# A change to a kernel

A Trainium2 kernel in raw Bass. Each change is traced through the code before it is run; then its result is given, and at the end why.

## The inputs

From the reference program:

~~~python
D_MODEL = 2048
BATCH = 1
SEQ = 256
DEPTH = 1
HEAD_DIM = 128
N_HEADS_A = 8
N_HEADS_B = 8
D_A = N_HEADS_A * HEAD_DIM
D_B = N_HEADS_B * HEAD_DIM
D_MIX = D_A + D_B
IDX_HEADS = 16
IDX_DIM = 64
DSA_TOPK_MAX = 256
MOBA_BLOCK = 256
MOBA_TOPK_MAX = 3
DSA_Q_CHUNK = 64
MOBA_Q_CHUNK = 16
RMS_EPS = 1e-6
NEG_INF = -1e30
COL_WIDTHS = [D_A, D_A, D_A, D_A,
              IDX_HEADS * IDX_DIM, IDX_DIM, IDX_HEADS,
              D_B, D_B, D_B, D_B]
D_IN = sum(COL_WIDTHS)
COL_SPLITS = [int(s) for s in np.cumsum(COL_WIDTHS)[:-1]]
D_MIX_2 = D_MODEL
RWKV_HEAD = 64
RWKV_WIDTH = D_MIX_2 // 2
RWKV_HEADS = RWKV_WIDTH // RWKV_HEAD
DECAY_LORA = 64
AAA_LORA = 64
GATE_LORA = 160
GN_EPS = 64e-5
QK_NOPE = 128
QK_ROPE = 64
V_HEAD = 128
MLA_WIDTH = D_MIX_2 - RWKV_WIDTH
MLA_HEADS = MLA_WIDTH // V_HEAD
Q_LORA = 512
KV_LORA = 512
ROPE_THETA = 10000.0
Q_BLOCK = 128
D_FF = 5632
CONV_W = 3
NORM_EPS = 1e-6
NEG_INF_2 = -1e30
D_IN_2 = sum(IN_SPLITS)
def setup_inputs(seed=0):
    out = dict(first_inputs(seed))
    for name, value in second_inputs(seed + 1).items():
        if name != "x":
            out[name + "_2"] = value
    return out
def setup_inputs(seed=0):
    import zlib
    import numpy as np
    out = dict(_drawn_inputs(seed))
    spreads = {}
    factors = {'b_ada': 5.589,
     'g_norm': 4.218,
     'q_norm_a': 8.0,
     'k_norm_a': 8.0,
     'k_norm_idx': 5.782,
     'q_norm_b': 8.0,
     'k_norm_b': 8.0,
     'rwkv_w2_2': 64.0,
     'rwkv_k_k_2': 27.481,
     'rwkv_gn_w_2': 16.184,
     'rwkv_gn_b_2': 45.61,
     'mla_q_norm_g_2': 8.0,
     'mla_kv_norm_g_2': 5.574,
     'ffn_conv_b_2': 27.61,
     'rwkv_k_a_2': 5.085,
     'rwkv_r_k_2': 3.729,
     'ffn_norm_g_2': 7.636}
    for name, (base, spread) in spreads.items():
        noise = np.random.default_rng([zlib.crc32(name.encode()), seed]).standard_normal(out[name].shape)
        drawn = base * np.exp(spread * noise) if base else spread * noise
        out[name] = jnp.asarray(drawn.astype(out[name].dtype))
    for name, factor in factors.items():
        out[name] = (out[name] * factor).astype(out[name].dtype)
    return out
~~~

## The kernel

This version passes the check below. Parts that the changes do not touch are left out, as marked.

~~~python
from contextlib import ExitStack
import numpy as np
import concourse.bass as bass
from concourse import mybir
F32 = mybir.dt.float32
F32R = mybir.dt.float32r
I32 = mybir.dt.int32
ALU = mybir.AluOpType
ACT = mybir.ActivationFunctionType
AX_X = mybir.AxisListType.X
ds = bass.ds
P = 128
L = 256
TT = L // P
D = 2048
KT = D // P
DH = 128
HEADS = 8
D_A = HEADS * DH
IDX_HEADS, IDX_DIM, TOPK = 16, 64, 64
IDX_COL = 4 * D_A
KW_COL = IDX_COL + IDX_HEADS * IDX_DIM
KW = IDX_DIM + IDX_HEADS
B_COL = KW_COL + KW
# ... lines 25 to 27 left out
NSLOT = 4
PK = 4
PIECES = KT // PK
CH = 512
RW = 1024
NP_ = 8
N = 64
C = 64
# ... lines 36 to 41 left out
ROPE = 64
# ... lines 43 to 66 left out
        self.eng, self.sem, self.n, self.i, self.per = eng, sem, 0, None, 0
# ... lines 68 to 75 left out
    def link(self, ins):
        self.mark(ins)
        self.wait()
# ... lines 79 to 85 left out
        self.sem, self.names, self.at = sem, names, 0
# ... lines 87 to 92 left out
def build(nc, a, out):
    ctx = ExitStack()
    with ctx:
        def sb(name, *shape, dt=F32):
            return ctx.enter_context(nc.sbuf_tensor(name, [P, *shape], dt))
        def sem(name):
            return ctx.enter_context(nc.semaphore(name))
        BANK = [ctx.enter_context(nc.psum_tensor(f"bank{i}", [P, 512], F32)) for i in range(8)]
# ... lines 101 to 104 left out
        X = sb("X", 0, TT, D)
        WR = sb("WR", 4096, NSLOT, PK * CH)
        WL = sb("WL", 4096, NSLOT, PK * CH, dt=F32R)
        WH = sb("WH", 12288, 2, PK * CH, dt=F32R)
        HX = sb("HX", 16384, 2, KT, L, dt=F32R)
        HH, HL = HX[:, 0], HX[:, 1]
        CW = sb("CW", 16384, KT, 32)
        YR = sb("YR", 20480, 8, L)
        cols = sb("cols", 24576, 4 * P)
        ident = sb("ident", 25088, P)
        level0T = sb("level0T", 25216, P)[:]
        small = sb("small", 25344, 512)
# ... lines 117 to 125 left out
        def at(off, *shape):
            n = int(np.prod(shape))
            assert off + n <= ARENA, (off, n)
            v = arena[:, off:off + n]
            used[0] = off + n
            if len(shape) == 1:
                return v
            names = "abcd"[:len(shape)]
            return v.rearrange(f"p ({' '.join(names)}) -> p {' '.join(names)}",
                               **{m: s for m, s in zip(names[1:], shape[1:])})
        def col(name, j=0, n=1):
            g, row, _ = VEC[name]
            return cols[:, g * P + row + j:g * P + row + j + n]
        mod = small[:, 0:48]
        cs = small[:, 48:64]
        gs = small[:, 64:80]
        qgain = small[:, 80:84]
        ss = small[:, 84:86]
# ... lines 144 to 149 left out
        hrstd = small[:, 216:232]
        top8 = small[:, 232:248].rearrange("p (t e) -> p t e", t=TT)
        cnt = small[:, 248:250]
        need = small[:, 250:252]
        kss = small[:, 252:254]
        krstd = small[:, 254:256]
        V1 = at(0, 2, TT, D_A)
# ... lines 157 to 163 stand in the diff
        QI = at(19968, 8, L)
        S_sb = at(16896, 2, SPAN)
        Pr = at(17664, 2, SPAN)
        PTs = at(18432, 2, SPAN)
        KI = at(22016, TT, KW)
        KIT = at(23200, L)
        KIX = at(22176, TT, 2, P)
        KB = at(22688, 2, L)
        relu = at(23200, 2, CH)
# ... lines 173 to 184 stand in the diff
        RKV = at(0, 24, L)
        HWA, HG0, HG1 = (at(6144 + 256 * i, L) for i in range(3))
# ... lines 187 to 189 left out
        CQ = at(9472, 4, LORA)
        YM = at(9472, TT, 1024)
        KPE = at(11520, TT, ROPE)
        CT = at(11648, 8, L)
        QN = at(13696, HEADS, L)
        KN = at(15744, HEADS, L)
# ... lines 196 to 227 left out
        Zi = [[at(22528 + 512 * par + 256 * s_, 4, N) for s_ in range(2)] for par in range(2)]
        Vp = [[at(15360 + 512 * par + 256 * s_, 4, N) for s_ in range(2)] for par in range(2)]
        Xi, T2, P1, Us = ([at(16384 + 512 * i + 256 * s_, 4, N) for s_ in range(2)] for i in range(4))
        LM = [[at(18432 + 1280 * s_ + 256 * i, 4, N) for i in range(5)] for s_ in range(2)]
        ST = [at(20992 + 256 * s_, 4, N) for s_ in range(2)]
        RK = WR[:, 2, :].rearrange("p (f n) -> p f n", f=8)
        level = [masks[:, N * i:N * (i + 1)] for i in range(6)]
        block_tmp = level0T
        low_block, fold_tmp = masks[:, 768:896].rearrange("p (two n) -> p two n", two=2), masks[:, 896:960]
        upto_diag, below = low_block[:, 0, :], low_block[:, 1, :]
# ... lines 238 to 241 left out
        end_s = small[:, 264:296].rearrange("p (f c) -> p f c", c=NCH)
        mid_s = small[:, 296:328].rearrange("p (f c) -> p f c", c=NCH)
# ... lines 244 to 260 left out
        piece_in = [sem(f"piece_in{s}") for s in range(NSLOT)]
        piece_done = sem("piece_done")
        lo_ready_dve = sem("lo_ready_dve")
        half_done = sem("half_done")
        act_took, dve_took = sem("act_took"), sem("dve_took")
        x_in, params_in = sem("x_in"), sem("params_in")
        rows_clear, consts_set = sem("rows_clear"), sem("consts_set")
# ... lines 268 to 273 stand in the diff
        xT_ready, xT_taken = sem("xT_ready"), sem("xT_taken")
        kiT_taken, ki_ready = sem("kiT_taken"), sem("ki_ready")
        ki_var, ki_rstd, kix_ready, kixT_ready, kb_ready = map(sem, ["ki_var", "ki_rstd", "kix_ready", "kixT_ready", "kb_ready"])
# ... lines 277 to 283 left out
        row_took, bgate_in, c_in, cT_ready, x_scaled = map(sem, ["row_took", "bgate_in", "c_in", "cT_ready", "x_scaled"])
        x_updated = sem("x_updated")
        stored = sem("stored")
        hi_ready, lo_ready, ht_ready, a_ready, c_wide = map(
            sem, ["hi_ready", "lo_ready", "ht_ready", "a_ready", "c_wide"])
# ... lines 289 to 343 left out
        def attention_act(act, heads, base, S_sb, Pr, PTs, beside=lambda h: None):
            def exps(h):
# ... lines 346 to 348 left out
                for t, (c0, w) in enumerate(((0, P), (P, L))):
                    act.activation(Pr[:, h % 2, c0:c0 + w], S_sb[:, h % 2, c0:c0 + w], ACT.Exp,
                                   bias=nmax[:, 2 * h + t:2 * h + t + 1],
                                   accum_out=rowsum[:, 2 * h + t:2 * h + t + 1]).then_inc(probs_ready, 1)
            def turn(h):
# ... lines 354 to 356 left out
                act.activation(PTs[:, h % 2, :], BANK[2 + h % 2][:, 0:SPAN], ACT.Copy).then_inc(probsT_taken, 1)
# ... lines 358 to 364 left out
        def attention_dve(dve, own, heads, base, bias, coef, emit, S_sb, beside=lambda h: None):
# ... lines 366 to 391 left out
        PARAM_DMAS = len(PARAMS) + 1 + 3 + 1
# ... lines 393 to 402 stand in the diff
        n_c = n_wag + PIECES
        n_rkv = n_c + 3 * PIECES
        n_low = n_rkv + 6 * PIECES
        n_uq = n_low + 2
        n_ukv = n_uq + 4
        n_g2 = n_ukv + 4
        n_wo2 = n_g2 + 2
# ... lines 410 to 422 stand in the diff
            if n_wag <= n < n_wag + PIECES:
# ... lines 424 to 430 stand in the diff
        WO2_ORDER = [(c, q) for qs in ((2, 3), (0, 1)) for c in (0, 1) for q in qs] + [
# ... lines 432 to 436 left out
        def lows_before(n):
            split = [m for m in range(n) if not whole(m)]
            both = sum(shared(m) for m in split)
            return 2 * len(split) - both, both
        def low_part(eng, n, s, more, ready):
            w = (s, width_of(n), tiles_of(n))
            eng.wait_ge(hi_ready, more * 2 + (2 * nth(n) + s + 1))
            eng.tensor_tensor(half(WL, n % NSLOT, *w), half(WR, n % NSLOT, *w), half(WH, nth(n) % 2, *w),
                              ALU.subtract).then_inc(ready, 1)
# ... lines 446 to 461 left out
        def view(tensor, at_slot, width, k=PK):
            return tensor[:, at_slot, :].rearrange("p (k n) -> p k n", k=k)[:, :, 0:width]
# ... lines 464 to 466 left out
        def _(sp):
            def load(n, src, width, k=PK, shift=0):
                if n >= NSLOT or not isinstance(shift, int):
                    sp.wait_ge(piece_done, shift + (n - NSLOT + 1))
                sp.dma_start(view(WR, n % NSLOT, width, k), src).then_inc(piece_in[n % NSLOT], 16)
            def chunk(n, w, c0, width, shift=0):
                for q in range(PIECES):
                    src = w[q * PK * P:(q + 1) * PK * P, ds(c0, width)]
                    load(n + q, src.rearrange("(k p) n -> p k n", p=P), width, shift=shift)
            w_ada, w_in, w_out = a["w_ada"][0], a["w_in"][0], a["w_out"][0]
            def ada_row(n, k, c0):
# ... lines 478 to 485 stand in the diff
                v = a[name]
# ... lines 487 to 489 left out
                if name == "rwkv_mu_2":
                    for r0, rn, c0, w in ((0, 26, 0, P), (26, 1, 26 * P, 32)):
                        sp.dma_start(rows[row + r0:row + r0 + rn, g, 0:w],
                                      v[c0:c0 + rn * w].rearrange("(a n) -> a n", a=rn)).then_inc(params_in, 16)
                else:
                    sp.dma_start(rows[row:row + r, g, :], v.rearrange("(a n) -> a n", n=P)).then_inc(params_in, 16)
            for tap in range(3):
                g, row, r = VEC[f"conv{tap}"]
# ... lines 498 to 512 stand in the diff
                chunk(n_wo, w_out, i * CH, CH, shift=i * PIECES)
            w_in2, w_uq, w_ukv = a["w_in_2"][0], a["mla_w_uq_2"][0], a["mla_w_ukv_2"][0]
            chunk(n_wag, w_in2, WAG_COL, 3 * P)
            for j in range(3):
                chunk(n_c + PIECES * j, w_in2, CQ_COL + sum(C_WIDTH[:j]), C_WIDTH[j])
            with sp.Fori(0, 6) as i:
                chunk(n_rkv, w_in2, i * CH, CH, shift=i * PIECES)
            def low_rank(n, name, p0, r0, r):
                sp.wait_ge(piece_done, n - NSLOT + 1)
                sp.dma_start(WR[p0:p0 + r, n % NSLOT, 0:RW], a[name][0, r0:r0 + r, :]).then_inc(piece_in[n % NSLOT], 16)
            low_rank(n_low, "rwkv_w2_2", 0, 0, 64)
            low_rank(n_low + 1, "rwkv_a2_2", 64, 0, 64)
            for n, w, width in ((n_uq, w_uq, 2 * (DH + ROPE)), (n_ukv, w_ukv, 4 * DH)):
                for j in range(4):
                    load(n + j, w[:, j * width:(j + 1) * width].rearrange("(k p) n -> p k n", p=P), width)
            low_rank(n_g2, "rwkv_g2_2", 0, 0, P)
            low_rank(n_g2 + 1, "rwkv_g2_2", 0, P, 32)
            for m, (c, q) in enumerate(WO2_ORDER):
                if m == 1:
                    sp.wait_ge(bonus_ready, 4)
                elif m == 2:
                    sp.wait_ge(y_sum, 1)
                src = a["w_out_2"][0][q * PK * P:(q + 1) * PK * P, c * CH:(c + 1) * CH]
                load(n_wo2 + m, src.rearrange("(k p) n -> p k n", p=P), CH)
            with sp.Fori(0, FF // CH) as i:
                for j, w in enumerate(("ffn_w_gate_2", "ffn_w_up_2")):
                    chunk(n_gu + PIECES * j, a[w][0], i * CH, CH, shift=i * (2 * PIECES))
            wd = a["ffn_w_down_2"][0]
            with sp.Fori(0, FT // PK) as i:
                for c in range(4):
                    src = wd[ds(i * (PK * P), PK * P), c * CH:(c + 1) * CH]
                    load(n_dn + c, src.rearrange("(k p) n -> p k n", p=P), CH, shift=i * PIECES)
            for s in range(2):
                for t in range(TT):
                    sp.wait_ge(fin_ready, TT * s + t + 1)
                    o = slice(s * D // 2, (s + 1) * D // 2)
                    sp.dma_start(out[0, t * P:(t + 1) * P, o], XN3[:, t, o]).then_inc(stored, 16)
            sp.wait_ge(stored, 16 * 2 * TT)
        @block.gpsimd
        def _(pool):
# ... lines 553 to 570 left out
            pool.memset(KIX[:, :, :, :], 0.0).then_inc(consts_set, 1)
            def low(n, more=0):
                for s in range(1 if shared(n) else 2):
                    low_part(pool, n, s, more, lo_ready)
            def lows(first, end):
# ... lines 576 to 583 stand in the diff
            lows(n_rkv, n_low)
            own.link(pool.memset(I2, 0.0))
# ... lines 586 to 596 left out
            pool.wait_ge(piece_done, n_low)
# ... lines 598 to 606 left out
            pool.memset(small[:, 507:508], 0.0).then_inc(k_mod, 1)
            pool.wait_ge(piece_done, n_g2)
            own.mark(pool.tensor_tensor(RK, R_, K_, ALU.mult))
            own.wait()
            pool.memset(small[:, 501:502], 0.0).then_inc(rk_raw, 1)
# ... lines 612 to 615 left out
            pool.wait_ge(piece_done, n_g2)
# ... lines 617 to 671 left out
        def _(pe):
            def split(n, k, more=0, pk=PK):
                by_pool, by_dve = lows_before(n)
                if k == pk // 2 and shared(n):
                    pe.wait_ge(lo_ready_dve, more + (by_dve + 1))
                elif k % (pk // 2) == 0:
                    pe.wait_ge(lo_ready, more * (1 if shared(n) else 2) + (by_pool + k // (pk // 2) + 1))
            def done(k, last, pk=PK):
                if k == pk // 2 - 1:
                    last.then_inc(half_done, 1)
                elif k == pk - 1:
                    last.then_inc(piece_done, 1)
            def arrived(n):
                pe.wait_ge(piece_in[n % NSLOT], 16 * (n // NSLOT + 1))
            def product(out, stat, mov, start, stop):
                pe.matmul(out, stat[0], mov[0], start=start, stop=False, skip_group_check=True)
                pe.matmul(out, stat[0], mov[1], start=False, stop=False, skip_group_check=True)
                return pe.matmul(out, stat[1], mov[0], start=False, stop=stop, skip_group_check=True)
            def tok_chunk(n, pair, width, more=0, begin=lambda kk: None, rot=0):
                for q in range(PIECES):
                    wh, wl = view(WH, nth(n + q) % 2, width), view(WL, (n + q) % NSLOT, width)
                    for k in range(PK):
                        kk = q * PK + k
# ... lines 695 to 701 left out
            def feat_chunk(n, pair, width, more=0, begin=lambda kk: None, pk=PK):
                for q in range(KT // pk):
                    wh, wl = view(WH, nth(n + q) % 2, width, pk), view(WL, (n + q) % NSLOT, width, pk)
                    for k in range(pk):
                        kk = q * pk + k
                        begin(kk)
                        split(n + q, k, more, pk)
                        for f in range(width // P):
                            o = slice(f * P, (f + 1) * P)
                            last = product(BANK[2 * pair + f // 2][:, (f % 2) * L:(f % 2 + 1) * L],
                                           (wh[:, k, o], wl[:, k, o]), (HH[:, kk, :], HL[:, kk, :]),
                                           kk == 0 and f % 2 == 0, kk == KT - 1)
                        done(k, last, pk)
            def wide_chunk(n, first, width, more=0, begin=lambda kk: None):
                for q in range(PIECES):
                    wh, wl = view(WH, nth(n + q) % 2, width), view(WL, (n + q) % NSLOT, width)
                    for k in range(PK):
                        kk = q * PK + k
# ... lines 720 to 728 left out
                        done(k, last)
            def ada_piece(n, k, bank):
                arrived(n)
                for g in range(4):
                    o = slice(32 * g, 32 * g + 32)
# ... lines 734 to 745 stand in the diff
                    pe.wait_ge(xT_taken, 2 * (base + g - 1))
                for f in range(2):
                    for t in range(TT):
                        o = bank[:, f * L + t * P:f * L + (t + 1) * P]
                        x = src[:, t, (2 * g + f) * P:(2 * g + f + 1) * P]
# ... lines 751 to 756 left out
            def taken(ht, *turn):
                def begin(kk):
                    if kk % 2 == 0:
                        if turn and kk // 2 + 2 < 8:
                            turn[0](kk // 2 + 2)
                        pe.wait_ge(ht_ready, ht + kk // 2 + 1)
                return begin
            pe.wait_ge(consts_set, 1)
# ... lines 765 to 772 stand in the diff
            last.then_inc(colsT_ready, 1)
# ... lines 774 to 797 stand in the diff
                w = (t + 1) * P
# ... lines 799 to 802 left out
                pe.matmul(BANK[4 + t][:, 0:2 * w].rearrange("p (a n) -> p a n", a=2), QI[:, j, t * P:(t + 1) * P], KB[:, :, 0:w],
                          start=True, stop=True).then_inc(idx_ready, 1)
            def index_from(s):
                def begin(kk):
                    if kk % 2 == 1:
                        index_step(s + kk // 2)
# ... lines 809 to 814 stand in the diff
                    tok_chunk(n_br + PIECES * j, (j + 1) % 2, CH, more=b * (8 * PIECES),
                              **(dict(begin=index_from(8 * (j - 5))) if b == 0 and j in (5, 6) else {}))
# ... lines 817 to 826 left out
            pe.wait_ge(c_wide, 2)
            pe.wait_ge(act_took, ACT_RKV)
# ... lines 829 to 838 left out
            def gate_chunk(g):
                o = slice(32 * g, 32 * g + 1)
                if g >= 2:
                    pe.wait_ge(gate_took, g - 1)
# ... lines 843 to 849 stand in the diff
                if c >= 2:
                    pe.wait_ge(x_updated, 2 * (c - 1))
                tok_chunk(n_wo + PIECES * c, c % 2, CH, **(dict(begin=taken(8, turn_y)) if c == 0 else {}))
# ... lines 853 to 860 left out
            for j in range(3):
                if j == 1:
                    pe.wait_ge(xT_taken, 2 * 24)
                elif j == 2:
                    pe.wait_ge(act_took, ACT_RKV + 2)
                tok_chunk(n_c + PIECES * j, 2 + (1 + j) % 2, C_WIDTH[j])
            def rkv_chunk(i, j):
# ... lines 868 to 871 left out
                else:
                    pe.wait_ge(act_took, ACT_RKV + 6)
# ... lines 874 to 881 left out
            pe.wait_ge(act_took, ACT_RKV + 6)
# ... lines 883 to 1130 left out
            def down(g, first, final, more=0):
                pe.wait_ge(a_ready, more + (g + 1))
                for c in range(4):
# ... lines 1134 to 1136 left out
                    wh, wl = view(WH, nth(n) % 2, CH), view(WL, n % NSLOT, CH)
# ... lines 1138 to 1151 left out
        def _(act):
            own = Chain(act, act_chain_s)
            act.dma_start(c_rows[0:KT, :], a["c"][0].rearrange("(a n) -> a n", n=P)).then_inc(c_in, 16)
            for t in range(TT):
                act.dma_start(X[:, t, :], a["x"][0, t * P:(t + 1) * P, :]).then_inc(x_in, 16)
            def high(n, more=0, first=lambda s: None):
                for s in range(2):
                    first(s)
                    if s == 0:
                        act.wait_ge(piece_in[n % NSLOT], more * (16 // NSLOT) + 16 * (n // NSLOT + 1))
                    if nth(n) >= 2 or not isinstance(more, int):
                        if s == 0:
                            act.wait_ge(half_done, more + (nth(n) - 1))
                        else:
                            act.wait_ge(piece_done, more + (SPLIT[nth(n) - 2] + 1))
                    w = (s, width_of(n), tiles_of(n))
                    act.activation(half(WH, nth(n) % 2, *w), half(WR, n % NSLOT, *w), ACT.Copy).then_inc(hi_ready, 1)
            def rest_then_next(n, more=0, following=True, rest=True):
                for q in (2, 3, 4, 5)[0 if rest else 2:4 if following else 2]:
                    high(n + q, more)
            def sqrt_of(dst, src):
                return act.activation(dst, src, ACT.Sqrt)
            def read_chunk(n, pair, dsts, func=ACT.Copy, more=0, width=CH, parts=P):
                act.wait_ge(piece_done, more + (n + PIECES))
                for t, dst in enumerate(dsts):
                    act.activation(dst, BANK[2 * pair + t][0:parts, 0:width], func).then_inc(act_took, 1)
            act.wait_ge(cT_ready, 1)
# ... lines 1179 to 1196 stand in the diff
                    for f in range(2):
                        k = 2 * g + f
                        act.activation(dsts[k], BANK[4 + (base + g) % 2][:, f * L:(f + 1) * L], ACT.Copy,
                                       scale=gains[k] if gains else 1.0).then_inc(xT_taken, 1)
            def take_split(hf, groups, base, ht, n, gains=None, biases=None):
                for g in range(groups):
# ... lines 1203 to 1205 left out
                    if g >= 2:
                        act.wait_ge(ht_ready, ht + g - 1)
                    for f in range(2):
                        k = 2 * g + f
                        src = BANK[4 + (base + g) % 2][:, f * L:(f + 1) * L]
                        if biases:
                            ins = act.activation(hf[:, g % 2, f, :], src, ACT.Identity, bias=biases[k], scale=gains[k])
                        else:
# ... lines 1214 to 1241 stand in the diff
                act.wait_ge(idx_ready, s + 1)
                if s >= 2:
                    act.wait_ge(relu_used, s - 1)
                act.activation(relu[:, t, 0:w], BANK[4 + t][:, 0:w], ACT.Relu).then_inc(relu_ready, 1)
            for b in range(2):
                more = b * (8 * PIECES)
                for j in range(8):
# ... lines 1249 to 1261 stand in the diff
                        if j >= 2:
                            act.wait_ge(headT_ready, b * 4 + (j - 1))
                        read_chunk(n, pair, [stage[:, j % 2, t, :] for t in range(TT)], more=more)
                    elif j < 6:
                        read_chunk(n, pair, [V1[:, ds(b, 1), t, (j - 4) * CH:(j - 3) * CH].rearrange("p o n -> p (o n)")
# ... lines 1267 to 1270 left out
                    if 1 <= j <= 4:
                        c = j - 1
                        act.wait_ge(headT_ready, b * 4 + c + 1)
                        dst = QT if c < 2 else KTT
                        for g in range(2):
                            h = 4 * (c % 2) + 2 * g
                            act.activation(dst[:, ds(b, 1), h:h + 2, :].rearrange("p o a n -> p (o a n)"),
                                           BANK[4 + 2 * (c % 2) + g][:, :], ACT.Copy,
                                           scale=qgain[:, ds(b + (0 if c < 2 else 2), 1)]).then_inc(headT_taken, 1)
            act.wait_ge(piece_done, n_gate)
            act.dma_start(gate_row, a["b_ada"][0:1, 2 * D:3 * D].to_broadcast([P, D])).then_inc(bgate_in, 16)
            def gate_then_high(h):
                if h == 2 * HEADS - 1:
                    act.wait_ge(piece_done, n_gate + KT)
                    act.activation(gate_sum, BANK[0][:, :], ACT.Copy).then_inc(row_took, 1)
# ... lines 1286 to 1289 left out
            def squares(c, junk, base):
                for t in range(TT):
                    act.wait_ge(x_updated, base + 2 * c + t + 1)
                    act.activation(junk[:, t, c * CH:(c + 1) * CH], X[:, t, c * CH:(c + 1) * CH], ACT.Square,
                                   accum_out=sq4[:, 4 * t + c:4 * t + c + 1]).then_inc(ssq_ready, 1)
            def norm_act(q):
                act.wait_ge(var_ready, q + 1)
                sqrt_of(rstd, rstd).then_inc(rstd_ready, 1)
# ... lines 1298 to 1434 left out
            for g in range(4):
                act.wait_ge(y_normed, g + 1)
                for k in (2 * g, 2 * g + 1):
                    act.activation(YR[:, k, :], YR[:, k, :], ACT.Identity, bias=col("rwkv_gn_b_2", k),
                                   scale=col("rwkv_gn_w_2", k)).then_inc(y_scaled, 1)
# ... lines 1440 to 1447 left out
            act.dma_start(fg_row, a["final_norm_g_2"].rearrange("(o n) -> o n", o=1).to_broadcast([P, D])).then_inc(fg_in, 16)
# ... lines 1449 to 1466 left out
        def _(dve):
# ... lines 1468 to 1471 left out
            def norm_dve(q):
                if q:
                    dve.wait_ge(ssq_ready, 2 + 8 * q)
                    own.link(dve.tensor_reduce(ss, sq4.rearrange("p (t c) -> p t c", t=TT), AX_X, ALU.add))
                else:
                    dve.wait_ge(ssq_ready, 2)
                inverse_mean(rstd, ss, D).then_inc(var_ready, 1)
            def make_diag(q):
                dve.wait_ge(rstd_ready, q + 1)
                for t in range(TT):
                    dve.tensor_scalar(diag[:, t, :], ident[:], rstd[:, t:t + 1], None, ALU.mult).then_inc(xn_ready, 1)
            def ht_split(hf, groups, base, first):
                for g in range(groups):
                    k = slice(first + 2 * g, first + 2 * g + 2)
# ... lines 1486 to 1496 stand in the diff
            for g, r in enumerate(GROUP_ROWS):
                last = dve.tensor_copy(cols[:, g * P:g * P + r], BANK[6][:, g * P:g * P + r])
            last.then_inc(cols_ready, 1)
            dve.wait_ge(cols_ready, 1)
# ... lines 1501 to 1521 stand in the diff
                own.link(dve.tensor_reduce(kss[:, t:t + 1], square[:, t, 0:IDX_DIM], AX_X, ALU.add))
            inverse_mean(krstd, kss, IDX_DIM).then_inc(ki_var, 1)
            dve.wait_ge(ki_rstd, 1)
            dve.wait_ge(consts_set, CONSTS)
            for t in range(TT):
                for lo in range(2):
# ... lines 1528 to 1573 left out
            for b in range(2):
                for j in range(4):
# ... lines 1576 to 1578 left out
                    dve.wait_ge(act_took, b * 16 + 6 + 2 * (j + 1))
# ... lines 1580 to 1586 left out
                        last = dve.tensor_scalar(v, v, hr[:, g:g + 1], None, ALU.mult)
                    last.then_inc(head_normed, 1)
# ... lines 1589 to 1595 stand in the diff
                return dve.scalar_tensor_tensor(out=z, in0=o, scalar=inv, in1=z, op0=ALU.mult, op1=ALU.mult)
            attention_dve(dve, own, 2 * HEADS, 0,
# ... lines 1598 to 1607 left out
            for c in range(4):
# ... lines 1609 to 1611 left out
                dve.wait_ge(piece_done, n_wo + PIECES * (c + 1))
# ... lines 1613 to 1683 left out
            with dve.Fori(0, 3) as i:
                own.enter(i, 4)
                for j in range(2):
# ... lines 1687 to 1691 left out
                    for f in range(4):
                        last = dve.scalar_tensor_tensor(out=RKV[:, ds(8 * i + (4 * j + f), 1), :].rearrange("p o n -> p (o n)"),
# ... lines 1694 to 1840 left out
            def gate_up(i):
# ... lines 1842 to 1855 left out
                for f in range(4):
                    w = lambda t: cols[:, ds(4 * i + (tap[t] + f), 1)]
                    last = dve.scalar_tensor_tensor(out=CV[:, f, :], in0=RAWF[:, f, 0:L], scalar=w(0), in1=CV[:, f, :],
# ... lines 1859 to 1921 left out
~~~

## The check

Each version is built for the chip and then run in the instruction-level simulator with its race detector on. The run must end, and the outputs must be finite and agree with the reference within bounds. A version can fail by a data race, a semaphore race, a deadlock, NaN or inf, wrong values, a read of memory that it has not written, or a refusal by the build. The simulator fills memory that was never written with NaN and refuses most reads of bytes that still belong to an earlier tile.

## Change 1, to the kernel above

~~~diff
--- before.py
+++ after.py
@@ -157,7 +157,7 @@
         Z1 = at(4096, 2, TT, D_A)
         QT = at(8192, 2, HEADS, L)
         KTT = at(12288, 2, HEADS, L)
-        XN = at(8192, TT, D)
+        XN = [at(o, D) for o in (5120, 19968)]
         rows = at(16384, 4, P)
         stage = at(16896, 2, TT, CH)
         square = at(18944, TT, CH)
@@ -173,12 +173,15 @@
         score = at(24224, SPAN)
         work = at(24608, SPAN)
         kin_g = at(24992, IDX_DIM)
-        mod_row = at(4096, 2, CH)
+        mod_row = at(4096, CH)
+        CA = at(4608, KT, 32)
+        ada_w = [at(8192 + PK * CH * i, PK * CH) for i in range(4)]
         gate_sum = at(19200, CH)
         xT = at(0, KT, L)
         c_rows = at(16896, P)
         gate_row = at(19968, D)
         group_col = ident[:].rearrange("p (g m) -> p g m", m=32)[:, :, 0]
+        half_col = small[:, 400:402]
         ones = level0T
         wo_tmp = at(10752, 2, CH)
         hf1 = at(16896, 2, 2, L)
@@ -268,6 +271,8 @@
         pool_chain, dve_chain_s, act_chain_s = sem("pool_chain"), sem("dve_chain"), sem("act_chain")
         colsT_ready, cols_ready = sem("colsT_ready"), sem("cols_ready")
         cs_ready = sem("cs_ready")
+        ada_in = [sem(f"ada_in{s}") for s in range(4)]
+        ada_done = sem("ada_done")
         mod_ready, mod_cols_ready = sem("mod_ready"), sem("mod_cols_ready")
         gate_ready, gate_took = sem("gate_ready"), sem("gate_took")
         ssq_ready, var_ready, rstd_ready, xn_ready = sem("ssq_ready"), sem("var_ready"), sem("rstd_ready"), sem("xn_ready")
@@ -393,10 +398,8 @@
         block = ctx.enter_context(nc.Block())
         RAW_C = 4 * 6 + 3
         ACT_RKV = 38
-        n_ada = 0
-        n_kw = n_ada + 2 * KT
-        n_qi = n_kw + 1
-        n_br = n_qi + 2 * PIECES
+        n_in = 0
+        n_br = n_in + 3 * PIECES
         n_gate = n_br + 16 * PIECES
         n_wo = n_gate + KT
         n_wag = n_wo + 4 * PIECES
@@ -410,13 +413,13 @@
         n_gu = n_wo2 + 4 * PIECES
         n_dn = n_gu + 2 * (FF // CH) * PIECES
         def whole(n):
-            return n < n_kw or n_gate <= n < n_wo or n_low <= n < n_wo2
+            return n_gate <= n < n_wo or n_low <= n < n_wo2
         C_WIDTH = (384, 384, 320)
         C_PARTS = [[((0, 384), 0, (0, 384))],
                    [((0, 128), 0, (384, 512)), ((128, 384), 1, (0, 256))],
                    [((0, 256), 1, (256, 512)), ((256, 320), 2, (0, 64))]]
         def width_of(n):
-            if n == n_kw:
+            if n_in <= n < n_in + 4 * PIECES and n % 4 == 0:
                 return P
             if n_c <= n < n_rkv:
                 return C_WIDTH[(n - n_c) // PIECES]
@@ -424,7 +427,7 @@
                 return 3 * P
             return CH
         def tiles_of(n):
-            return KT if n == n_kw else PK
+            return PK
         def nth(n):
             return n - sum(whole(m) for m in range(n))
         n_end = n_dn + 4 * (FT // PK)
@@ -478,8 +481,20 @@
                 if n >= NSLOT:
                     sp.wait_ge(piece_done, n - NSLOT + 1)
                 sp.dma_start(WR[:, n % NSLOT, :], w_ada[k * P:(k + 1) * P, c0:c0 + D]).then_inc(piece_in[n % NSLOT], 16)
-            for k in range(NSLOT):
-                ada_row(n_ada + k, k, D)
+            w_mod = w_ada[:, 0:2 * D].rearrange("(i k p) (h c n) -> i c p k h n", k=2, p=P, h=2, c=4)
+            def ada_quarter(m, first, end):
+                for i in range(first, end):
+                    n = 8 * m + i
+                    if n >= 4:
+                        sp.wait_ge(ada_done, n - 3)
+                    for k in range(2):
+                        sp.dma_start(ada_w[n % 4][:, k * 2 * CH:(k + 1) * 2 * CH].rearrange("p (h n) -> p h n", h=2),
+                                     w_mod[i, m, :, k]).then_inc(ada_in[n % 4], 16)
+            def in_piece(q, i):
+                c0, width = ((KW_COL, P), (IDX_COL, CH), (IDX_COL + CH, CH), (0, CH))[i]
+                src = w_in[q * PK * P:(q + 1) * PK * P, c0:c0 + width]
+                load(n_in + 4 * q + i, src.rearrange("(k p) n -> p k n", p=P), width)
+            ada_quarter(0, 0, 4)
             sp.wait_ge(rows_clear, 1)
             for name, _ in PARAMS:
                 g, row, r = VEC[name]
@@ -498,15 +513,22 @@
                 sp.dma_start(rows[row:row + r, g, :],
                               a["ffn_conv_w_2"][0, tap, :].rearrange("(a n) -> a n", n=P)).then_inc(params_in, 16)
             sp.dma_start(kin_g, a["k_norm_idx"][0:1, :].to_broadcast([P, IDX_DIM])).then_inc(params_in, 16)
-            for k in range(NSLOT, KT):
-                ada_row(n_ada + k, k, D)
-            for k in range(KT):
-                ada_row(n_ada + KT + k, k, 0)
-            load(n_kw, w_in[:, KW_COL:KW_COL + P].rearrange("(k p) n -> p k n", p=P), P, KT)
-            for j in range(2):
-                chunk(n_qi + PIECES * j, w_in, IDX_COL + j * CH, CH)
-            with sp.Fori(0, 2) as b, sp.Fori(0, 8) as j:
-                chunk(n_br, w_in, b * B_COL + j * CH, CH, shift=b * (8 * PIECES) + j * PIECES)
+            ada_quarter(0, 4, 8)
+            for q in range(4):
+                in_piece(q, 0)
+                in_piece(q, 1)
+                if q < 3:
+                    ada_quarter(q + 1, 0, 3)
+                in_piece(q, 2)
+                if q < 3:
+                    ada_quarter(q + 1, 3, 5)
+                in_piece(q, 3)
+                if q < 3:
+                    ada_quarter(q + 1, 5, 8)
+            with sp.Fori(1, 8) as j:
+                chunk(n_br, w_in, j * CH, CH, shift=j * PIECES)
+            with sp.Fori(0, 8) as j:
+                chunk(n_br + 8 * PIECES, w_in, B_COL + j * CH, CH, shift=j * PIECES)
             for k in range(KT):
                 ada_row(n_gate + k, k, 2 * D)
             with sp.Fori(0, 4) as i:
@@ -576,8 +598,7 @@
                 with pool.Fori(0, (end - first) // PIECES) as i:
                     for q in range(PIECES):
                         low(first + q, i * PIECES)
-            low(n_kw)
-            lows(n_qi, n_gate)
+            lows(n_in, n_gate)
             lows(n_wo, n_wag)
             for n in range(n_wag, n_rkv):
                 low(n)
@@ -734,12 +755,41 @@
                     last = pe.matmul(bank[o, :], CW[:, k, :], WR[:, n % NSLOT, g * CH:(g + 1) * CH], start=k == 0,
                                      stop=k == KT - 1)
                 last.then_inc(piece_done, 1)
+            def mod_piece(n):
+                i = n % 8
+                pe.wait_ge(ada_in[n % 4], 32 * (n // 4 + 1))
+                if i == 0 and n >= 8:
+                    pe.wait_ge(mod_ready, n // 8)
+                for g in range(4):
+                    o = slice(32 * g, 32 * g + 32)
+                    last = pe.matmul(BANK[0][o, :], CA[:, 2 * i + g // 2, :], ada_w[n % 4][:, g * CH:(g + 1) * CH],
+                                     start=i == 0, stop=i == 7)
+                last.then_inc(ada_done, 1)
             def mod_cols(m):
                 pe.wait_ge(row_took, m + 1)
                 for j in range(4):
-                    last = pe.matmul(BANK[2 + m][:, 4 * j:4 * j + 4], mod_row[:, m, j * P:(j + 1) * P], group_col,
+                    last = pe.matmul(BANK[0][:, 2 * j:2 * j + 2], mod_row[:, j * P:(j + 1) * P], half_col,
                                      start=True, stop=True)
                 last.then_inc(mod_cols_ready, 1)
+            def piece(n, q, token, first, width):
+                wh, wl = view(WH, nth(n) % 2, width), view(WL, n % NSLOT, width)
+                for k in range(PK):
+                    kk = q * PK + k
+                    if kk % 2 == 0:
+                        pe.wait_ge(ht_ready, kk // 2 + 1)
+                    split(n, k)
+                    if token:
+                        for t in range(TT):
+                            o = slice(t * P, (t + 1) * P)
+                            last = product(BANK[first + t][:, 0:width], (HH[:, kk, o], HL[:, kk, o]),
+                                           (wh[:, k, :], wl[:, k, :]), kk == 0, kk == KT - 1)
+                    else:
+                        for f in range(width // P):
+                            o = slice(f * P, (f + 1) * P)
+                            last = product(BANK[first + f // 2][:, (f % 2) * L:(f % 2 + 1) * L],
+                                           (wh[:, k, o], wl[:, k, o]), (HH[:, kk, :], HL[:, kk, :]),
+                                           kk == 0 and f % 2 == 0, kk == KT - 1)
+                    done(k, last)
             def to_feature(src, g, first, base, scaled=False):
                 bank = BANK[first + (base + g) % 2]
                 if base + g >= 2:
@@ -765,8 +815,8 @@
             pe.wait_ge(c_in, 16)
             pe.transpose(BANK[7][:, 0:KT], c_rows[0:KT, :], ident[0:KT, 0:KT]).then_inc(cT_ready, 1)
             pe.wait_ge(c_wide, 1)
-            for k in range(KT // 2):
-                ada_piece(n_ada + k, k, BANK[0])
+            for n in range(4):
+                mod_piece(n)
             pe.wait_ge(params_in, PARAM_DMAS * 16)
             for g, r in enumerate(GROUP_ROWS):
                 last = pe.transpose(BANK[6][:, g * P:g * P + r], rows[0:r, g, :], ident[0:r, 0:r])
@@ -774,24 +824,26 @@
             pe.wait_ge(xn_ready, 2)
             for g in range(8):
                 to_feature(X, g, 4, 0, scaled=True)
-            for k in range(KT // 2, KT):
-                ada_piece(n_ada + k, k, BANK[0])
-            for k in range(KT):
-                ada_piece(n_ada + KT + k, k, BANK[1])
-                if k == 3:
-                    mod_cols(0)
-            mod_cols(1)
-            feat_chunk(n_kw, 0, P, begin=taken(0), pk=KT)
-            feat_chunk(n_qi, 1, CH)
-            pe.wait_ge(kiT_taken, 1)
-            for t in range(TT):
-                last = pe.transpose(BANK[6][:, t * P:t * P + P], KIT[:, t * P:(t + 1) * P], ident[:])
-            last.then_inc(ki_ready, 1)
-            feat_chunk(n_qi + PIECES, 0, CH)
+            for n in range(4, 8):
+                mod_piece(n)
+            for q in range(4):
+                more = 8 * (q + 1)
+                mod_cols(q)
+                for i, (token, first, width) in enumerate(((False, 1, P), (False, 4, CH), (False, 6, CH), (True, 2, CH))):
+                    if q < 3:
+                        for n in range(*((0, 3), (3, 5), (5, 7), (7, 8))[i]):
+                            mod_piece(more + n)
+                    piece(n_in + 4 * q + i, q, token, first, width)
+                    if q == 3 and i == 1:
+                        pe.wait_ge(kiT_taken, 1)
+                        for t in range(TT):
+                            last = pe.transpose(BANK[0][:, t * P:t * P + P], KIT[:, t * P:(t + 1) * P], ident[:])
+                        last.then_inc(ki_ready, 1)
+            pe.wait_ge(act_took, 4)
             pe.wait_ge(kix_ready, 4)
             for lo in range(2):
                 for t in range(TT):
-                    last = pe.transpose(BANK[6][:, lo * L + t * P:lo * L + (t + 1) * P], KIX[:, t, lo, :], ident[:])
+                    last = pe.transpose(BANK[4][:, lo * L + t * P:lo * L + (t + 1) * P], KIX[:, t, lo, :], ident[:])
             last.then_inc(kixT_ready, 1)
             def index_step(s):
                 j, t = s // 2, s % 2
@@ -809,6 +861,8 @@
                 return begin
             for b in range(2):
                 for j in range(8):
+                    if b == 0 and j == 0:
+                        continue
                     if b == 0 and j == 1:
                         pe.wait_ge(kb_ready, 1)
                     pe.wait_ge(act_took, b * 16 + 6 + 2 * j - 2)
@@ -843,7 +897,7 @@
                 pe.matmul(BANK[6 + g % 2][:, :], ones[o, :], gate_sum[o, :], start=True, stop=True).then_inc(gate_ready, 1)
             turn_y(0)
             turn_y(1)
-            pe.wait_ge(row_took, 3)
+            pe.wait_ge(row_took, 5)
             gate_chunk(0)
             gate_chunk(1)
             for c in range(4):
@@ -1179,18 +1233,13 @@
             act.activation(cs, BANK[7][:, 0:KT], ACT.Silu).then_inc(cs_ready, 1)
             act.wait_ge(x_in, 32)
             for t in range(TT):
-                act.activation(XN[:, t, :], X[:, t, :], ACT.Square, accum_out=ss[:, t:t + 1]).then_inc(ssq_ready, 1)
+                act.activation(XN[t], X[:, t, :], ACT.Square, accum_out=ss[:, t:t + 1]).then_inc(ssq_ready, 1)
             act.wait_ge(var_ready, 1)
             sqrt_of(rstd, rstd).then_inc(rstd_ready, 1)
             for g in range(8):
                 act.wait_ge(xT_ready, g + 1)
                 act.activation(xT[:, 2 * g:2 * g + 2, :].rearrange("p f n -> p (f n)"), BANK[4 + g % 2][:, :],
                                ACT.Copy).then_inc(xT_taken, 2)
-            for m in range(2):
-                act.wait_ge(piece_done, n_ada + KT * (m + 1))
-                act.activation(mod_row[:, m, :], BANK[m][:, :], ACT.Copy).then_inc(row_took, 1)
-            high(n_kw)
-            high(n_qi)
             def take_feature(dsts, base, gains=None):
                 for g in range(len(dsts) // 2):
                     act.wait_ge(xT_ready, base + g + 1)
@@ -1214,28 +1263,36 @@
                             ins = act.activation(hf[:, g % 2, f, :], src, ACT.Copy, scale=gains[k] if gains else 1.0)
                         ins.then_inc(xT_taken, 1)
                 high(n + 3)
-            act.wait_ge(mod_ready, 1)
-            for k in range(KT):
-                act.activation(xT[:, k, :], xT[:, k, :], ACT.Identity, bias=mod[:, k:k + 1],
-                               scale=gs[:, k:k + 1]).then_inc(x_scaled, 1)
-            high(n_qi + 1)
-            act.wait_ge(piece_done, n_kw + 1)
-            act.activation(KIT, BANK[0][:, 0:L], ACT.Copy).then_inc(kiT_taken, 1)
-            rest_then_next(n_qi)
+            for q in range(4):
+                act.wait_ge(ada_done, 8 * (q + 1))
+                act.activation(mod_row, BANK[0][:, :], ACT.Copy).then_inc(row_took, 1)
+                high(n_in + 4 * q)
+                act.wait_ge(mod_ready, q + 1)
+                for k in range(4 * q, 4 * q + 4):
+                    act.activation(xT[:, k, :], xT[:, k, :], ACT.Identity, bias=mod[:, k:k + 1],
+                                   scale=gs[:, k:k + 1]).then_inc(x_scaled, 1)
+                high(n_in + 4 * q + 1)
+                if q == 3:
+                    act.wait_ge(piece_done, n_in + 13)
+                    act.activation(KIT, BANK[1][:, 0:L], ACT.Copy).then_inc(kiT_taken, 1)
+                high(n_in + 4 * q + 2)
+                high(n_in + 4 * q + 3)
             act.wait_ge(ki_ready, 1)
             for t in range(TT):
-                act.activation(KI[:, t, :], BANK[6][:, t * P:t * P + KW], ACT.Copy).then_inc(act_took, 1)
-            for j in range(2):
-                if j == 1:
-                    high(n_qi + PIECES + 2)
-                    act.wait_ge(ki_var, 1)
-                    sqrt_of(krstd, krstd).then_inc(ki_rstd, 1)
-                    for q in (3, 4, 5):
-                        high(n_qi + PIECES + q)
-                read_chunk(n_qi + PIECES * j, (1 + j) % 2, [QI[:, 4 * j + 2 * t:4 * j + 2 * t + 2, :].rearrange(
-                    "p a n -> p (a n)") for t in range(TT)])
+                act.activation(KI[:, t, :], BANK[0][:, t * P:t * P + KW], ACT.Copy).then_inc(act_took, 1)
+            def take_queries(j):
+                act.wait_ge(piece_done, n_in + 14 + j)
+                for t in range(TT):
+                    act.activation(QI[:, 4 * j + 2 * t:4 * j + 2 * t + 2, :].rearrange("p a n -> p (a n)"),
+                                   BANK[4 + 2 * j + t][:, :], ACT.Copy).then_inc(act_took, 1)
+            take_queries(0)
+            high(n_br + PIECES)
+            act.wait_ge(ki_var, 1)
+            sqrt_of(krstd, krstd).then_inc(ki_rstd, 1)
+            take_queries(1)
+            high(n_br + PIECES + 1)
             act.wait_ge(kixT_ready, 1)
-            act.activation(KB.rearrange("p a n -> p (a n)"), BANK[6][:, :], ACT.Copy).then_inc(kb_ready, 1)
+            act.activation(KB.rearrange("p a n -> p (a n)"), BANK[4][:, :], ACT.Copy).then_inc(kb_ready, 1)
             def index_relu(s):
                 t = s % 2
                 w = (t + 1) * 2 * P
@@ -1249,13 +1306,14 @@
                     n, pair = n_br + PIECES * j, (j + 1) % 2
                     scoring = b == 0 and j in (5, 6)
                     relus = lambda p: dict(first=lambda s: index_relu(8 * (j - 5) + 2 * p + s)) if scoring else {}
-                    high(n + 2, more, **relus(0))
-                    high(n + 3, more, **relus(1))
+                    if b or j:
+                        high(n + 2, more, **relus(0))
+                        high(n + 3, more, **relus(1))
                     if 1 <= j <= 4:
                         act.wait_ge(head_var, b * 4 + j)
                         hr = hrstd[:, 8 * ((j - 1) % 2):8 * ((j - 1) % 2) + 8]
                         sqrt_of(hr, hr).then_inc(head_rstd, 1)
-                    if b == 0 or j < 7:
+                    if (b == 0 or j < 7) and b + j:
                         high(n + 4, more, **relus(2))
                         high(n + 5, more, **relus(3))
                     if j < 4:
@@ -1486,11 +1544,12 @@
                     dve.wait_ge(xT_taken, 2 * (base + g + 1))
                     own.link(dve.tensor_copy(HH[:, k, :], hf[:, g % 2]))
                     dve.tensor_tensor(HL[:, k, :], hf[:, g % 2], HH[:, k, :], ALU.subtract).then_inc(ht_ready, 1)
-            def spread_c():
-                dve.tensor_copy(CW[:, :, :], cs.unsqueeze(2).to_broadcast([P, KT, 32])).then_inc(c_wide, 1)
+            def spread_c(dst):
+                dve.tensor_copy(dst, cs.unsqueeze(2).to_broadcast([P, KT, 32])).then_inc(c_wide, 1)
             dve.wait_ge(consts_set, 1)
             dve.wait_ge(cs_ready, 1)
-            spread_c()
+            spread_c(CA)
+            own.link(dve.tensor_tensor(half_col, group_col[:, 0:2], group_col[:, 2:4], ALU.add))
             norm_dve(0)
             make_diag(0)
             dve.wait_ge(colsT_ready, 1)
@@ -1501,21 +1560,20 @@
             for b in range(2):
                 own.mark(dve.tensor_scalar(qgain[:, b:b + 1], col(("q_norm_a", "q_norm_b")[b]), float(DH) ** -0.5, None, ALU.mult))
                 own.mark(dve.tensor_copy(qgain[:, 2 + b:3 + b], col(("k_norm_a", "k_norm_b")[b])))
-            def add_bias(m, at_col):
-                by_block = lambda v: v.rearrange("p (g j) -> p j g", g=4)
-                dve.wait_ge(mod_cols_ready, m + 1)
-                return dve.tensor_tensor(by_block(mod[:, at_col:at_col + KT]),
-                                         BANK[2 + m][:, 0:KT].rearrange("p (j g) -> p j g", g=4),
-                                         by_block(col("b_ada", at_col, KT)), ALU.add)
-            own.link(add_bias(0, KT))
-            own.link(dve.tensor_scalar(gs, mod[:, KT:2 * KT], 1.0, None, ALU.add))
-            own.link(dve.tensor_tensor(gs, gs, col("g_norm", 0, KT), ALU.mult))
-            add_bias(1, 0).then_inc(mod_ready, 1)
-            for g in range(8):
-                k = slice(2 * g, 2 * g + 2)
-                dve.wait_ge(x_scaled, 2 * (g + 1))
-                own.link(dve.tensor_copy(HH[:, k, :], xT[:, k, :]))
-                dve.tensor_tensor(HL[:, k, :], xT[:, k, :], HH[:, k, :], ALU.subtract).then_inc(ht_ready, 1)
+            two_rows = lambda v: v.rearrange("p (h k) -> p h k", h=2)
+            for q in range(4):
+                o = slice(4 * q, 4 * q + 4)
+                dve.wait_ge(mod_cols_ready, q + 1)
+                own.link(dve.tensor_tensor(two_rows(mod[:, 0:2 * KT])[:, :, o],
+                                           BANK[0][:, 0:8].rearrange("p (j h) -> p h j", h=2),
+                                           two_rows(col("b_ada", 0, 2 * KT))[:, :, o], ALU.add))
+                dve.scalar_tensor_tensor(out=gs[:, o], in0=mod[:, KT + 4 * q:KT + 4 * q + 4], scalar=1.0,
+                                         in1=col("g_norm", 4 * q, 4), op0=ALU.add, op1=ALU.mult).then_inc(mod_ready, 1)
+                for g in (2 * q, 2 * q + 1):
+                    k = slice(2 * g, 2 * g + 2)
+                    dve.wait_ge(x_scaled, 2 * (g + 1))
+                    own.link(dve.tensor_copy(HH[:, k, :], xT[:, k, :]))
+                    dve.tensor_tensor(HL[:, k, :], xT[:, k, :], HH[:, k, :], ALU.subtract).then_inc(ht_ready, 1)
             dve.wait_ge(act_took, 2)
             for t in range(TT):
                 own.link(dve.tensor_tensor(square[:, t, 0:IDX_DIM], KI[:, t, 0:IDX_DIM], KI[:, t, 0:IDX_DIM], ALU.mult))
@@ -1589,7 +1647,7 @@
                 if b == 0:
                     choose_keys()
             dve.wait_ge(piece_done, n_gate)
-            spread_c()
+            spread_c(CW[:, :, :])
             def emit(h, t, o, inv):
                 b, hh = h // HEADS, h % HEADS
                 z = Z1[:, b, t, hh * DH:(hh + 1) * DH]
~~~

### Trace

1. Hunks in order.
   - XN becomes two blocks, 5120..7168 and 19968..22016.
   - mod_row shrinks to 4096..4608. CA (4608..5120), four ada_w slots (8192..16384) and half_col (small 400:402) are new.
   - Semaphores ada_in[4] and ada_done are new.
   - Numbering becomes n_in = 0, n_br = 12. whole, width_of and tiles_of change.
   - SP interleaves ada quarters with 16 input pieces, then runs Fori(1, 8) and Fori(0, 8).
   - Pool replaces `low(n_kw)` and `lows(n_qi, n_gate)` by `lows(n_in, n_gate)`.
   - PE gets mod_piece, a new mod_cols and piece. It uses banks 0 (mod), 1 (kw), 4-7 (queries) and 2-3 (first branch chunk), skips b=0 j=0, and waits for row_took 5.
   - ACT and DVE work per quarter. KI and KB move to banks 0 and 4.

2. Arena. rows sits at 16384, exactly where ada_w ends. xT is 0..4096, mod_row 4096..4608, CA 4608..5120, XN[0] from 5120. XN[1] shares 19968 with QI; ACT writes both, Squares first, and the rstd/ht/piece chain stands between them. QT and KTT lie over ada_w, but ACT fills them only after headT_ready of branch chunks, behind all 32 mod pieces in PE order. No overlap is live.

3. Does the ada ring hold? Piece n issues two DMAs of 16 on ada_in[n%4], and PE waits for `32 * (n // 4 + 1)`. SP reuses a slot after `ada_done >= n - 3`. n=4 waits for 1 and n=31 for 28. All of piece n's increments are in before those of n+4 are issued, so each wait has one meaning.

4. Can SP and PE block each other? SP loads in_piece 0 and 1, then ada 8..10 (ada_done 5..7), piece 2, ada 11, 12 (8, 9), piece 3, ada 13..15 (10..12). PE runs mod_cols(0), mod 8-10, piece 0, mod 11-12, piece 1, mod 13-14, piece 2, mod 15, piece 3. ada 12 needs ada_done 9, which is mod_piece(8); its data is loaded and it waits only for mod_ready 1. In quarter 1, piece 4 needs piece_done 1 and ada 18 needs ada_done 15 (mod 14, ahead of piece 2). ACT's wait for ada_done 16 needs piece 2, whose high was issued in quarter 0. At q=3, ACT waits for piece_done 13 after high(12) and high(13). No cycle appears.

5. Bank 0. mod_piece group g writes partitions 32g and up. ACT copies after ada_done 8(q+1), mod_cols waits for row_took, DVE reads after mod_cols_ready, and mod_piece(8) waits for mod_ready 1. mod_ready sits on the instruction after a linked bank read, so writer and readers alternate. The next mod_row write waits for ada_done 8(q+2), issued after mod_cols(q); the Trainium skill's TensorE page gives matmuls completing in program order.

6. Is the modulation layout right? g = 2k+h, the stationary is CA[2i+k], and half_col adds group columns 0+2 and 1+3, so it sums both k for each h. Output column 2j+h is rearranged to (h, j) and lands in mod[h*16 + 4q + j]. w_mod columns are h*2048 + c*512 + n. h=1 is the scale half, and gs adds 1 and multiplies by g_norm. half_col is linked on DVE before xn_ready, which PE waits for. This agrees.

7. Other banks. Banks 4 and 5 are emptied by xT_taken, which precedes x_scaled and ht_ready; bank 6 is read for cols before DVE emits ht_ready. KI goes to bank 0 after kiT_taken; ACT reads it as act_took 1, 2. KIX is transposed to bank 4 after act_took 4, the end of take_queries(0). Branch j=1 writes banks 0 and 1 after act_took 6. The total is 2+4+32 = 38 = ACT_RKV. row_took is 4 quarters plus gate_sum, 5.

8. Highs. ACT runs high 0..15, then 16 and 17, then at j=1 highs 18, 19 and 20, 21. Python unrolls n here, so width_of is evaluated at the real n: P for 0, 4, 8, 12 and CH from 16. Entering b=1, piece 44 is split at b=0 j=7 as high(n + 4) with n+4 = 44, width CH. The highs are right.

9. Pool lows. The body is
   `with pool.Fori(0, (end - first) // PIECES) as i:` / `low(first + q, i * PIECES)`.
   With first = 0 and end = n_gate = 76, there are 19 trips. low_part takes `w = (s, width_of(n), tiles_of(n))` from the static n = first + q; `more` enters only the hi_ready wait. Does q=0 get the right width on every trip?
   - Trips i=0..3 are pieces 0, 4, 8, 12, kw pieces of width P = 128: right.
   - Trip i=4 is piece 16, the first piece of branch chunk j=1, loaded and rounded at CH = 512. Pool still uses width_of(0) = 128.
   - Trip i=18 is piece 72, also 128 instead of 512.
   The earlier version kept n_kw outside the loop and began at n_qi, so all static widths were CH.

10. What does PE read there? tok_chunk(16, 0, 512) takes `view(WL, 0, 512)`, columns 0:512 of each k. half is left out, but its width argument has to act: slots are laid out by view at stride CH with only 0:width loaded. Whatever shared says (left out), `range(1 if shared(n) else 2)` always leaves s=0, k = 0 and 1, to Pool. So columns 128:512 there receive no subtraction.

11. Are those bytes NaN? WR and WL are both declared at 4096 with four slots of 2048, ending at 12288 where WH starts; X fills 0..4096. The numbers put WL on WR, so the split is in place. The unsubtracted columns hold the raw weight w, written by the slot's DMA. That DMA is ordered through piece_in, hi_ready and lo_ready before PE, and the next load waits for piece_done. The read is ordered and finite.

12. Size of the error. product adds stat[0]*mov[0], stat[0]*mov[1] and stat[1]*mov[0]. With mov[1] = w in place of w - hi(w), the contribution of kk = 0 and 1 at least (and 2, 3 where not shared) is about doubled, for columns 128:512 of every chunk from piece 16 to 75. That hits queries, keys, values and gates of both branches. It is far above a rounding error, and RMS normalisation of heads does not undo it.

13. Weighing. Counts, waits, arena and bank handovers close. The semaphore counts of lows are unchanged by width, so nothing hangs and no wait reveals the fault. The static width in Pool's rolled loop is wrong on every schedule. The in-place placement makes the bytes read finite rather than NaN; were WL separate, its columns 128:512 would be unwritten. The expected first failure is wrong values.

Verdict before the run: it gives wrong values (chance of passing: 5 in 100).

### Result

The version read memory that it had not written, or went out of bounds.

~~~text
RuntimeError: Attempt to read data for sbuf tensor WL_51 (id: 9) accessed memory that's potentially conflicting with
  - WR_50 (line 104, 
~~~

## Trying a fix

Step 9 found the fault: `lows(n_in, n_gate)` freezes kw width P into q=0, trips 4 to 18. Columns 128:512 of WL stay WR's bytes, hence the refused WL_51 read; the message is cut after "line 104,". Only Pool's rolled loop mixes widths, so its first sixteen pieces need static numbers.

~~~diff
--- before.py
+++ after.py
@@ -599,5 +599,7 @@
                     for q in range(PIECES):
                         low(first + q, i * PIECES)
-            lows(n_in, n_gate)
+            for n in range(n_in, n_br + PIECES):
+                low(n)
+            lows(n_br + PIECES, n_gate)
             lows(n_wo, n_wag)
             for n in range(n_wag, n_rkv):
~~~

Pieces 0 to 15 get their own widths, and the loop covers 16 to 75 in 15 trips, all at CH. Its hi_ready waits start from nth(16) = 16, so the counts stay those of the old loop. Provided `shared` is uniform below n_gate, lo_ready is unchanged too. The remaining risk is a second fault that the early refusal hid, such as another user of small 400:402 in left-out code; the printed hand-overs of banks and arena appear to close. Chance of passing: 84 in 100.

The patched version failed with a data race.

~~~text
RaceCondition: Single-core race (core 0)
WRITE(WR_50) without proper synchronization with prior op WRITE(WR_50) that updates piece_in2 to 640, but this WRITE only waited on piece_in2 >= 624. The prior op is SDMA packets on HWDGE queue of SP (qSPDynamicHW) engines 0,1,2,3,4,5,6,7,8,9,10,11,12,13,14,15 (#247 on engine 0).
Prior Instruction I-469 :  SP DMACopy wait:S[piece_done]>=155 out=[dt.float32@WR_50_set+4096:[[8192, 128], [1, 1024]]] in=[dt.float32@in_rwkv_g2_2_set:[[1024, 128], [1, 1024]]] queue=qSPDynamicHW mode=Copy oob_is_err=True cce_op=AluOpType.bypass single_packet=False ant_dge_precooked=True  update:S[piece_in2]+=16
[cut]
~~~

### A second try, on top of the first

The refused WL read is gone; a fault that it hid shows. I-469 waits piece_done >= 155, so it loads piece 158 = n_g2 into slot 2, piece_in2 640. The later WRITE of WR_50 waited only for 624; it is cut from the message, but likely Pool's `RK` product, since `RK = WR[:, 2, :]` is fixed and Pool waits for piece_done n_g2. Change 1 moved n_br from 41 to 12, so n_g2 fell from 187 (slot 3) to 158 (slot 2). Piece n_wo2 + 1, guarded by bonus_ready, moved from slot 2 to 1, and n_wo2 + 2, guarded by y_sum, from 3 to 2. Moving RK alone may leave whatever y_sum protects. One filler piece after the gate rows restores all these slots; it needs a load, a piece_done increment and a place in `whole`, which n_wo supplies.

~~~diff
--- before.py
+++ after.py
@@ -402,5 +402,5 @@
         n_br = n_in + 3 * PIECES
         n_gate = n_br + 16 * PIECES
-        n_wo = n_gate + KT
+        n_wo = n_gate + KT + 1
         n_wag = n_wo + 4 * PIECES
         n_c = n_wag + PIECES
@@ -532,4 +532,5 @@
             for k in range(KT):
                 ada_row(n_gate + k, k, 2 * D)
+            ada_row(n_gate + KT, 0, 2 * D)
             with sp.Fori(0, 4) as i:
                 chunk(n_wo, w_out, i * CH, CH, shift=i * PIECES)
@@ -901,4 +902,6 @@
             turn_y(1)
             pe.wait_ge(row_took, 5)
+            arrived(n_gate + KT)
+            pe.transpose(BANK[0][:, 0:P], ident[:], ident[:]).then_inc(piece_done, 1)
             gate_chunk(0)
             gate_chunk(1)
~~~

n_g2 becomes 159, slot 3, and n_wo2 + 1 becomes 162, slot 2, behind bonus_ready. The filler's transpose uses bank 0 after ACT's gate_sum copy and before the first output chunk restarts that bank. SP's load of n_wo + 3 now waits for it, which closes no printed cycle. Risks are left-out code that waits for n_wo pieces too early, or that relies on the parity of nth for WH, which change 1 also moved. Chance of passing: 72 in 100.

The patched version passed the check.

The run confirms both patches together, in the simulator and not on a chip; the filler's hunks were not tested singly. Widths and slots are cured. The price is one unused load, one transpose and a tie of SP's load of `n_wo + 3` to PE. `RK = WR[:, 2, :]` stays fixed, for a later renumbering to break. The first forecast's "appear to close" was false for the slot that this line names. The race message is cut before it names the later write; that it is Pool's RK product is inferred from the slot number and the printed waits, and the passing run agrees with it. What y_sum protects was a guess at left-out lines.

## Why change 1 failed

The check refuses most reads of bytes that still belong to an earlier tile, finite or not. Before the change, the P-wide piece had its own `low(n_kw)` and each rolled loop saw CH alone, so all that PE read had been rewritten as WL.

The second fault has another rule: a buffer fixed in one slot of the ring is safe only while no load may enter that slot during its life. Pool waits for `piece_done` to reach n_g2, which orders nothing against the load of piece n_g2 itself. The old numbering kept that load in another slot and put the load behind bonus_ready in RK's slot.

A chip would be harmed. By the code, PE would multiply the raw weight in place of its low part, giving finite wrong sums. This was not run.

The trace in hindsight. Steps 9 and 10 found the first fault. Step 11 stopped short: "The read is ordered and finite" holds for the values, but it does not make the read allowed in the simulator. Step 13's "The expected first failure is wrong values", built on it, was false, and so was the verdict's kind of failure. They asked whether the read was ordered and whether the bytes were NaN, but not under which name the bytes had last been written, though step 11 had itself placed WL on WR. The refusal is met at the read, before any output can be compared.

Step 13's claim that counts, waits, arena and bank handovers close was false for a slot that no step visited: `RK = WR[:, 2, :]`. Renumbering moved n_g2 from slot 3 to slot 2, and the run after the first try showed a write racing with the load of that piece into slot 2.

Step 8's "evaluated at the real n" is false for b=1. There `high(n + 2, more)` and its neighbours get a static number that is 32 below the piece, with the rest in `more`. The widths are still right, because every static number used there, from 14 on, that is reached has width CH. In the patched version the filler moves it back to slot 3. The other counts hold on recounting: 19 trips, ACT_RKV 38, row_took 5.

To carry over. When pieces are renumbered or merged into a rolled loop, check that every helper fed a static index gives the same width on all trips, and recompute fixed slot numbers. If two names share bytes, a stale part read under the second name is refused by this simulator for most reads, even when its contents are finite.
